# A change to a kernel

A Trainium2 kernel in Tile. Each change is traced through the code before it is run; then its result is given, and at the end why.

## The inputs

From the reference program:

~~~python
D_MODEL = 1024
BATCH = 1
SEQ = 256
DEPTH = 1
N_META = 16
BLOCK = 128
PAD_FRONT = BLOCK - N_META
N_HEADS = 8
QK_NOPE = 64
QK_ROPE = 32
V_DIM = 64
Q_LORA = 256
KV_LORA = 128
ROPE_THETA = 10000.0
ATTN_SCALE = (QK_NOPE + QK_ROPE) ** -0.5
ATTN_WIDTH = N_HEADS * V_DIM
CONV_DIM = 512
CONV_GROUPS = 8
CONV_W = 3
MIX_WIDTH = ATTN_WIDTH + CONV_DIM
IN_COLS = Q_LORA + KV_LORA + QK_ROPE + 3 * CONV_DIM
SPLITS = [Q_LORA, Q_LORA + KV_LORA, Q_LORA + KV_LORA + QK_ROPE,
          Q_LORA + KV_LORA + QK_ROPE + CONV_DIM, Q_LORA + KV_LORA + QK_ROPE + 2 * CONV_DIM]
N_GROUPS = 4
EXPERTS_PER_GROUP = 8
N_EXPERTS = N_GROUPS * EXPERTS_PER_GROUP
TOP_K = 2
D_FF = 256
EPS = 1e-6
NEG_INF = -1e30
CHUNK = 64
Q_BLOCK = 128
DA_HEADS = 4
DA_HEAD_DIM = 64
DA_V_DIM = 2 * DA_HEAD_DIM
DA_WIDTH = DA_HEADS * DA_V_DIM
ALIBI_MAX = 8.0
RET_HEADS = 4
RET_QK_DIM = 64
RET_V_DIM = 128
RET_WIDTH = RET_HEADS * RET_V_DIM
MIX_WIDTH_2 = DA_WIDTH + RET_WIDTH
DA_V_COLS = DA_WIDTH
def setup_inputs(seed=0):
    out = dict(first_inputs(seed))
    for name, value in second_inputs(seed + 1).items():
        if name != "x":
            out[name + "_2"] = value
    return out
def setup_inputs(seed=0):
    import zlib
    import numpy as np
    out = dict(_drawn_inputs(seed))
    spreads = {}
    factors = {'b_group_router': 3.972,
     'attn_norm_g_2': 2.908,
     'da_lambda_q2_2': 7.501,
     'da_lambda_k2_2': 5.629,
     'da_subln_g_2': 7.81,
     'ffn_norm_g_2': 3.974,
     'router_group_b_2': 8.0,
     'router_expert_b_2': 8.0,
     'final_norm_g_2': 8.045,
     'da_lambda_q1_2': 8.0}
    for name, (base, spread) in spreads.items():
        noise = np.random.default_rng([zlib.crc32(name.encode()), seed]).standard_normal(out[name].shape)
        drawn = base * np.exp(spread * noise) if base else spread * noise
        out[name] = __import__('jax').numpy.asarray(drawn.astype(out[name].dtype))
    for name, factor in factors.items():
        out[name] = (out[name] * factor).astype(out[name].dtype)
    return out
~~~

## The kernel

This version passes the check below. Parts that the changes do not touch are left out, as marked.

~~~python
import collections
import itertools
import math
from contextlib import ExitStack
import numpy as np
import concourse.bass as bass
import concourse.tile as tile
from concourse import mybir
from concourse._compat import with_exitstack
F32 = mybir.dt.float32
F32R = mybir.dt.float32r
BF = mybir.dt.bfloat16
I32 = mybir.dt.int32
# ... lines 14 to 19 left out
T = 256
NM = 16
TA = T + NM
# ... lines 23 to 26 left out
CH = 2048
# ... lines 28 to 30 left out
def _consts():
    p = np.arange(128)
    c = {}
    c["ident"] = np.eye(128)
    c["iota"] = np.broadcast_to(np.arange(256), (128, 256))
    c["pslot"] = p[:, None] + 128.0 * np.arange(16)[None, :]
    c["eoff"] = np.broadcast_to(float(CAP[1]) * np.arange(32), (128, 32))
    c["gid"] = np.broadcast_to(np.arange(32) // 8, (128, 32))
    c["before"] = (p[:, None] < p[None, :]).astype(float)
    c["tri"] = np.where(p[None, :] <= p[:, None], 0.0, NEG)
    c["freq"] = np.broadcast_to(
        (np.float32(1.0) / np.power(np.float32(10000.0), np.arange(0, 32, 2, dtype=np.float32) / np.float32(32))),
        (128, 16))
    c["mpos"] = (p - 16.0)[:, None]
    dist = np.abs(p[:, None] - p[None, :]).astype(float)
    dist = np.where(p[None, :] // 64 <= p[:, None] // 64, dist, 1e32)
    c["dist"] = np.concatenate([128.0 + p[:, None] - p[None, :], dist], 1)
    c["heads"] = (p[:, None] // 16 == np.arange(512)[None, :] // 64).astype(float)
    rel = np.arange(256)[None, :] - p[:, None]
    for h in range(4):
        g = math.log1p(-2.0 ** (-5.0 - h))
        c[f"dec{h}"] = np.where(rel >= 0, np.exp(g * np.maximum(rel, 0)), 0.0)
    return {k: np.ascontiguousarray(v, np.float32) for k, v in c.items()}
# ... lines 54 to 63 left out
def layout(i):
    f = {k: np.asarray(v) for k, v in i.items()}
    g = lambda n: f[n][0]
    o = {}
    o["x"] = f["x"][0]
    o["meta"] = f["meta_tokens"]
    kt = lambda w: w.reshape(-1, 128, w.shape[1]).transpose(1, 0, 2)
    o["xt"] = kt(o["x"].T).reshape(128, 2, 1024).transpose(1, 0, 2)
    o["mt"] = kt(o["meta"].T).reshape(128, 128)
    w = g("w_in")
    o["wa"] = kt(w[:, :ZA]).reshape(128, 2, 4 * ZA).transpose(1, 0, 2)
    cv = kt(w[:, ZA:]).reshape(128, 8, 3, 4, 128)
    cv = cv.transpose(2, 3, 0, 1, 4)[[1, 2, 0]].reshape(3, 2, 2, 128, 1024)
    o["wc"] = cv.transpose(0, 1, 3, 2, 4).reshape(6, 128, CH)
    ukv = g("w_ukv").reshape(128, 8, 2, 64).transpose(0, 2, 1, 3).reshape(128, 1024)
    o["wuq"] = kt(g("w_uq")).reshape(128, -1)
    o["wukv"] = ukv
    o["wo"] = kt(g("w_out")).reshape(128, 4, CH).transpose(1, 0, 2)
    o["sgu"] = np.concatenate([kt(g("w_sh_gate")), kt(g("w_sh_up"))], 2).reshape(128, 2, CH).transpose(1, 0, 2)
    o["sd"] = kt(g("w_sh_down")).reshape(128, 2048)
# ... lines 84 to 91 stand in the diff
    last = g("expert_w_down_2")[30:].reshape(2, 4, 128, 4, 256).transpose(3, 2, 1, 0, 4)
    o["dn2"] = np.concatenate([o["dn2"][:-1], last.reshape(1, 4, 128, CH)], 0)
    w = kt(g("w_in_2"))
    nat = lambda a: w[:, :, a:a + 512].reshape(128, 2, CH).transpose(1, 0, 2)
    tr = lambda a: w[:, :, a:a + 512].reshape(128, 8, 2, 2, 128).transpose(2, 0, 3, 1, 4).reshape(2, 128, CH)
    o["wi2"] = np.stack([nat(1024), tr(0), tr(512), nat(2560), tr(1536), nat(2048)])
    o["wo2"] = kt(g("w_out_2")).reshape(128, 4, CH).transpose(1, 0, 2)
    o["wr"] = np.stack([np.concatenate([kt(g(a)), np.zeros((128, 8, 4), np.float32), kt(g(b))], 2).reshape(128, 320)
                        for a, b in (("w_group_router", "w_expert_router"),
                                     ("router_group_w_2", "router_expert_w_2"))])
    o["pmg"] = g("post_mix_norm")
    col = lambda v, n: v.reshape(n, 128).T
    row = lambda v: np.broadcast_to(v.reshape(1, -1), (128, v.size))
    pad = np.full((128, 4), NEG, np.float32)
    sm = {
        "qn": col(g("q_norm"), 2), "kvn": col(g("kv_norm"), 1), "aon": col(g("attn_out_norm"), 4),
        "con": col(g("conv_out_norm"), 4), "cw": g("conv_w").reshape(3, 4, 128).transpose(2, 1, 0).reshape(128, 12),
        "pmn": col(g("pre_mix_norm"), 8), "sub": col(g("da_subln_g_2"), 1),
        "gn1": col(g("pre_ffn_norm"), 8), "gn2": col(g("ffn_norm_g_2"), 8),
        "an2": col(g("attn_norm_g_2"), 8), "pf": col(g("post_ffn_norm"), 8), "fin": col(f["final_norm_g_2"], 8),
        "br1": np.concatenate([row(g("b_group_router")), pad, row(g("b_expert_router"))], 1),
        "br2": np.concatenate([row(g("router_group_b_2")), pad, row(g("router_expert_b_2"))], 1),
    }
    o["lam"] = np.concatenate([row(g(f"da_lambda_{n}_2")) for n in ("q1", "k1", "q2", "k2")], 1)
    o["small"] = np.concatenate([sm[n] for n, _ in SMALL], 1)
    cs = _consts()
    for n, grp in enumerate(CONST_GROUPS):
        o[f"c{n}"] = np.concatenate([cs[k] for k in grp], 1)
    pos = np.ascontiguousarray(f["positions"].reshape(2, 128).T.astype(np.int32)).view(np.float32)
    o["c0"] = np.concatenate([o["c0"], o.pop("small"), pos], 1)
    o["c2"] = np.concatenate([o["c2"], o.pop("lam")], 1)
    return {k: np.ascontiguousarray(v) for k, v in o.items()}
# ... lines 124 to 131 left out
def plan():
    def experts(n):
        units = CAP[n] // 4
        for p in range(units):
            early = n == 2 and p == units - 1
            if early:
                yield from ((f"dn{n}", p - 1, j) for j in range(4))
            yield from ((f"gu{n}", p, j) for j in range(8))
            if p and not early:
                yield from ((f"dn{n}", p - 1, j) for j in range(4))
            if n == 1 and p == 2:
                yield ("sd",)
        yield from ((f"dn{n}", units - 1, j) for j in range(4))
    yield from (("wa", 0), ("wa", 1), *[("wc", j) for j in range(4)], ("wuq",), ("wukv",), ("wc", 4), ("wc", 5))
    yield from (("wo", 2), ("wo", 3), ("wo", 0), ("wo", 1), ("pmg",), ("sgu", 0), ("sgu", 1))
    yield from experts(1)
    yield from (("wi2", i, j) for i in range(3) for j in range(2))
    yield ("c2",)
    yield from (("wi2", i, j) for i in range(3, 6) for j in range(2))
    yield from (("wo2", j) for j in range(4))
    yield from experts(2)
def steps(work, n=100, other=()):
    work, other = iter(work), iter(other)
    for _ in itertools.islice(work, n):
        next(other, None)
class Builder:
    def __init__(self, ctx, tc, a, out, trace=None):
        self.ctx, self.tc, self.nc, self.a, self.out = ctx, tc, tc.nc, a, out
        self.P = ctx.enter_context(tc.tile_pool(name="keep", bufs=1))
        self.S = ctx.enter_context(tc.tile_pool(name="slots", bufs=1))
        self.empty = collections.deque(range(NSLOT))
# ... lines 163 to 169 stand in the diff
        cs = {k: v.shape[1] for k, v in _consts().items()}
        self.coff = [_offsets([(k, cs[k]) for k in grp]) for grp in CONST_GROUPS]
        self.soff, self.sn = _offsets(SMALL)
    def phase(self, i, j=0):
        self.spare = SPARE[i][j]
    def note(self, *event):
        if not self.quiet:
            self.events.append((self.spare, *event))
    def take(self, shape, name, dt):
        if not self.trace:
            return Nothing()
        i = self.empty.popleft()
        t = self.S.tile(shape, dt, name=name, tag=f"s{i}")
        self.held[id(t)] = (i, t)
        return t
    def slot(self, shape, name, dt=F32):
        self.note("take")
        return self.take(shape, name, dt)
    def free(self, *tiles):
        for t in tiles:
            self.note("free")
            if self.trace:
                self.empty.append(self.held.pop(id(t))[0])
        self.ahead()
    def fits(self):
        e, n = len(self.empty) - 1, self.loaded + 1
        for spare, kind, *key in self.trace[len(self.events):]:
            if kind == "load":
                need = max(0, self.order[tuple(key)] + 1 - n)
                e, n = e - need, n + need
            else:
                e += 1 if kind == "free" else -1
            if e < spare:
                return False
        return True
    def ahead(self):
        if self.trace and not self.quiet:
            while self.empty and self.loaded < len(self.loads) and self.fits():
                self.load()
    def load(self):
        key = self.loads[self.loaded]
# ... lines 211 to 219 stand in the diff
            return [bass.AP(tensor=r.tensor, offset=r.offset, ap=[[0, 128], [1, D]]), self.a["wr"][0]]
        if key[0] == "wa":
            return [self.a["wa"][key[1]][:, e * 832:e * 832 + 832] for e in range(2)]
        if key == ("dn2", 15, 3):
            return [self.a["dn2"][15, 3][:, e * 1024:e * 1024 + 1024] for e in range(2)]
        ap = self.a[key[0]]
        for i in key[1:]:
            ap = ap[i]
        return [ap]
    def chunk(self, *key):
        self.note("load", *key)
        if not self.trace:
            return Nothing()
        while key not in self.ready:
            self.load()
        return self.ready.pop(key)
    def bank(self):
        return self.ps.tile([128, 512], F32, name="bank")
    def tmp(self, shape, name, dt=F32, bufs=1):
        return self.T.tile(shape, dt, name=name, bufs=bufs)
    def split(self, *keys):
        self.splits = collections.deque((key, e) for key in keys for e in range(2))
    def prepare(self, n=1, eng=None):
        for _ in range(min(n, len(self.splits))):
            key, e = self.splits.popleft()
            if e == 0:
                self.raw = self.chunk(*key)
            raw, w = self.raw[:, e * 1024:e * 1024 + 1024], self.slot([128, 2, CH // 2], "w", F32R)
            self.nc.scalar.activation(w[:, 0], raw, AF.Copy)
            (eng or (self.nc.vector, self.nc.gpsimd)[e]).tensor_tensor(w[:, 1], raw, w[:, 0].bitcast(F32),
                                                                      op=OP.subtract)
            if e:
                self.free(self.raw)
            self.parts.append(w)
    def part(self, ahead=1, eng=None):
        if not self.parts:
            self.prepare()
        w = self.parts.popleft()
        self.prepare(ahead, eng)
        return w
# ... lines 260 to 265 left out
        PE = self.nc.tensor
        PE.matmul(out, x[0], w[0], start=start, stop=False)
        PE.matmul(out, x[0], w[1], start=False, stop=False)
        PE.matmul(out, x[1], w[0], start=False, stop=stop)
# ... lines 270 to 287 left out
    def setup(self):
# ... lines 289 to 297 left out
        self.small, self.pos = c0[:, w:w + self.sn], c0[:, w + self.sn:].bitcast(I32)
# ... lines 299 to 321 left out
        V = self.nc.vector
# ... lines 323 to 335 left out
    def mixer1(self):
        nc, s = self.nc, self.s
        V, A, PE = nc.vector, nc.scalar, nc.tensor
# ... lines 339 to 342 left out
        def sub(shape):
            n = int(np.prod(shape[1:]))
            v = gen[:shape[0], off[0]:off[0] + n]
            off[0] += n
            if len(shape) == 2:
                return v
            names = "abcd"[:len(shape) - 1]
            return v.rearrange(f"p ({' '.join(names)}) -> p {' '.join(names)}",
                               **{c: d for c, d in zip(names[1:], shape[2:])})
# ... lines 352 to 358 left out
        xt = self.slot([128, 8, T], "xt")
        nc.scalar.dma_start(cT[:, 128:256], self.a["mt"])
        raw = {}
        for j in range(2):
            nc.sync.dma_start(xt[:, 4 * j:4 * j + 4].rearrange("p k t -> p (k t)"), self.a["xt"][j])
            raw[j] = self.chunk("wa", j)
# ... lines 365 to 370 left out
        def split_wa(j, e):
            if e == 0:
                wat.append(raw[j])
# ... lines 374 to 377 left out
            wa.append(w)
# ... lines 379 to 398 left out
        for x, y in ((xp[0], xp[1]), (xh[7][:, None], xl[7][:, None])):
            n, x, y = x.shape[1], x[:, :, 0:2], y[:, :, 0:2]
# ... lines 401 to 410 left out
        for j, x in ((0, h[:, 0]), (2, meta)):
            n = x.shape[0]
# ... lines 413 to 426 left out
        V.tensor_scalar(posf, posf, 16.0, None, op0=OP.add)
# ... lines 428 to 433 left out
        V.tensor_scalar(nn, nn, big, None, op0=OP.add)
        V.tensor_scalar(nn, nn, -big, None, op0=OP.add)
        p1 = 6.28125
        p2 = float(np.float32(int((2 * math.pi - p1) * 2 ** 21) / 2.0 ** 21))
# ... lines 438 to 493 left out
        def conv(i, done, then=(), between=()):
            for m in range(4):
                if m in then:
                    then[m]()
                w = self.part()
# ... lines 499 to 504 left out
                done(m, p[:, :258])
# ... lines 506 to 512 left out
        def gated(m, p):
            V.tensor_tensor(u[:, m], p, u[:, m], op=OP.mult)
            A.activation(y[:, m], u[:, m, 0:T], AF.Copy, scale=cw[:, 3 * m:3 * m + 1])
            for j in (1, 2):
                V.scalar_tensor_tensor(y[:, m], u[:, m, j:j + T], cw[:, 3 * m + j:3 * m + j + 1], y[:, m],
# ... lines 518 to 533 left out
        for j in range(2):
            for t in range(2):
                PE.transpose(pq[:, j * T + t * 128:j * T + t * 128 + 128], cn[:, t, j * 128:j * 128 + 128], id_)
        for j in range(2):
            V.tensor_scalar(cqT[:, j], pq[:, j * T:j * T + T], s["qn"][:, j:j + 1], None, op0=OP.mult)
        kT = [self.slot([96, 4, TA], "kT"), self.slot([96, 4, TA], "kT")]
        pr = bank()
        PE.transpose(pr[:32, 0:NM], kr[:NM, 2], id_[:NM, :NM])
        for t in range(2):
            PE.transpose(pr[:32, NM + t * 128:NM + t * 128 + 128], kr[:, t], id_)
        for e in range(2):
            V.tensor_copy(kT[e][64:96], pr[:32, None, :TA].to_broadcast([32, 4, TA]))
# ... lines 546 to 548 left out
        wuq = self.chunk("wuq")
        wq = wuq[:, 0:1536].rearrange("p (k c) -> p k c", c=768)
        for t in range(2):
            for e in range(2):
# ... lines 553 to 556 left out
                A.activation(q[:, t, 4 * e:4 * e + 4], p[:, :384].rearrange("p (a b) -> p a b", b=96), AF.Copy,
                             scale=float(np.float32((64 + 32) ** -0.5)))
        self.free(wuq)
        wkv = self.chunk("wukv")
# ... lines 561 to 577 left out
        qT = self.slot([96, 8, T], "qT")
# ... lines 579 to 586 left out
        mc = self.slot([128, 2, 4, T], "mc", F32R)
# ... lines 588 to 605 left out
        w = [self.part(0) for _ in range(2)]
# ... lines 607 to 637 left out
        g1 = self.chunk("pmg")
# ... lines 639 to 642 left out
        def feat_rstd(r=None):
# ... lines 644 to 646 left out
            if r is None:
                return self.rms(p[:, 0:2], 2, 512)
            q = tot[:, T:T + 2]
# ... lines 650 to 681 left out
        w = [self.part(0), self.part(0)]
# ... lines 683 to 702 left out
        ma = self.slot([128, 2, 4, T], "ma", F32R)
# ... lines 704 to 708 left out
        w = [self.part() for _ in range(4)]
# ... lines 710 to 755 left out
        moe.logits(1, done=False)
# ... lines 757 to 794 left out
    def mixer2(self):
        nc, s = self.nc, self.s
        V, A, PE = nc.vector, nc.scalar, nc.tensor
# ... lines 798 to 801 left out
        xT = [self.slot([128, 8, T], "xT", F32R) for _ in range(2)]
# ... lines 803 to 835 left out
        cube = lambda t, o, *d: t[:, o:o + int(np.prod(d))].rearrange(
            f"p ({' '.join('abcd'[:len(d)])}) -> p {' '.join('abcd'[:len(d)])}", **dict(zip("bcd", d[1:])))
        krT, rb, lj = cube(misc, 0, 2, T), misc[:, 512:768], misc[:, 768:832]
        nmx, sm, ssh = cube(misc, 832, 2, 4, 2), cube(misc, 848, 2, 4, 2), cube(misc, 864, 2, 2, 4)
        v, kT, aT1 = cube(vk, 0, 2, 512), cube(vk, 1024, 4, T), cube(vk, 1024, 2, 4, 128)
# ... lines 841 to 848 left out
        def nat(out, f, between=None):
            p = [bank(), bank()]
            for i in range(4):
                w = self.part()
# ... lines 853 to 863 left out
        def tra(done, eng=None):
            for m in range(4):
                w = self.part(1, eng if m > 1 else None)
                c = w.rearrange("p s (k c) -> p s k c", k=8)
                p = bank()
                for k in range(8):
                    self.mm3(p[:, :T], (c[:, 0, k], c[:, 1, k]), [x[:, k] for x in xT], k == 0, k == 7)
                done(m, p[:, :T])
# ... lines 872 to 875 left out
        qz = self.slot([128, 4, 2, T], "qz")
# ... lines 877 to 880 left out
        A.activation(rb, p[:, 0:T], AF.Copy)
# ... lines 882 to 891 left out
        P0, qrz, gs, vr = cube(pq, 0, 4, 2, 128), cube(pq, 1024, 2, 2, T), cube(misc, 1024, 2, 512), cube(pq, 0, 2, 512)
        zero(qrz)
        c2 = self.chunk("c2")
# ... lines 895 to 921 left out
        s0, s1, aT0 = cube(st, 0, 4, T), cube(st, 1024, 4, 128), cube(st, 1536, 1, 4, 128)
# ... lines 923 to 948 left out
        for m in range(2):
            p = bank()
            q = bank()
            for e in range(2):
                PE.matmul(p[:, e * T:e * T + T], krT[:, m, 0:128], qrz[:, m, e], start=True, stop=True)
                PE.matmul(q[:, e * 128:e * 128 + 128], krT[:, m, 128:256], qrz[:, m, e, 128:256], start=True,
                          stop=True)
            for e in range(2):
                d = k2[f"dec{2 * m + e}"]
                V.tensor_tensor(s0[:, 2 * m + e], p[:, e * T:e * T + T], d, op=OP.mult)
# ... lines 959 to 990 left out
        mT = [self.slot([128, 8, T], "mT", F32R) for _ in range(2)]
# ... lines 992 to 1008 left out
        for k in range(2):
            w = self.part()
# ... lines 1011 to 1015 left out
        for k in (2, 3):
            w[k] = self.part()
# ... lines 1018 to 1025 left out
        def ended(t, e):
# ... lines 1027 to 1029 left out
        for k in range(4, 8):
            w[k] = self.part()
        ended(0, 0)
        ended(0, 1)
# ... lines 1034 to 1047 left out
        ended(1, 1)
# ... lines 1049 to 1051 left out
        moe.logits(1, done=False)
# ... lines 1053 to 1078 left out
        nc, V, A = self.nc, self.nc.vector, self.nc.scalar
# ... lines 1080 to 1093 left out
class MoE:
    def __init__(self, b, n, wr=None):
        self.b, self.n = b, n
        self.FW = 256 if n == 1 else 512
        self.C = CAP[n]
        self.X = 128 // self.C
        self.U = 32 // self.X
        self.eoff = b.k["eoff"]
        self.FC = self.FW // 128
        self.xT = b.slot([128, 8, T], "xT")
# ... lines 1104 to 1106 left out
        if n == 2:
            wr = self.Rc[:, 0:320]
            b.nc.scalar.dma_start(wr, b.a["wr"][1])
        self.wr = wr.rearrange("p (k c) -> p k c", c=40)
        self.pl = b.bank()
        self.pr = b.bank()
        self.ss, self.r = b.norms()
        self.lg = self.part(2, 40)
        self.mk, self.el, self.ov = (self.Wc[:, i * 64:i * 64 + 64].rearrange("p (t e) -> p t e", t=2)
                                     for i in range(3))
        self.M = self.part(2, 2, 32)
        self.rank = self.part(2, 32)
        self.g8 = self.part(2, 8)
        self.top = self.part(2, 8)
        self.gi = self.part(2, 8).bitcast(U32)
        self.idx = self.part(2, 8).bitcast(U32)
        self.Mb = self.part(2, 16).bitcast(BF)
        self.slot = self.part(2, 2)
        self.sgs = self.part(self.U, 2, 2)
        self.rs = self.part(2)
        self.G = [b.GS[:, 0:256 * i].rearrange("p (t s) -> p t s", t=2) for i in (1, 2)]
        self.pb = []
    def part(self, *shape):
        n = int(np.prod(shape))
        v = self.misc[:, self.off:self.off + n]
        self.off += n
        if len(shape) == 1:
            return v
        names = "abc"[:len(shape)]
        return v.rearrange(f"p ({' '.join(names)}) -> p {' '.join(names)}", **dict(zip(names[1:], shape[1:])))
    def squares(self, t, halves=(0, 1)):
        self.b.squares(self.ss, self.b.h, t, halves)
    def root(self, t):
        self.b.root(self.r, self.ss, slice(t, t + 1))
    def turn(self, t, halves=(0, 1)):
        b = self.b
        g = b.s[f"gn{self.n}"]
        for j in halves:
            p = b.bank()
            for k in range(4):
                b.nc.tensor.transpose(p[:, k * 128:k * 128 + 128],
                                      b.h[:, t, (4 * j + k) * 128:(4 * j + k) * 128 + 128], b.k["ident"])
            b.nc.vector.tensor_tensor(self.xT[:, 4 * j:4 * j + 4, t * 128:t * 128 + 128],
                                      p.rearrange("p (k t) -> p k t", t=128),
                                      g[:, 4 * j:4 * j + 4, None].to_broadcast([128, 4, 128]), op=OP.mult)
    def logits(self, t, done=True):
# ... lines 1153 to 1156 left out
        if done:
# ... lines 1158 to 1163 left out
        b, V = self.b, self.b.nc.vector
# ... lines 1165 to 1175 left out
    def ranked(self, t):
        b, PE = self.b, self.b.nc.tensor
        R = self.pr[:, t * 32:t * 32 + 32]
        PE.matmul(R, b.onesb, b.ehalf, start=True, stop=False)
# ... lines 1180 to 1182 left out
    def place(self, t):
        V, R, ov = self.b.nc.vector, self.pr[:, t * 32:t * 32 + 32], self.ov[:, t]
        yield V.scalar_tensor_tensor(ov, R, float(-self.C), self.eoff, op0=OP.add, op1=OP.is_ge)
        yield V.scalar_tensor_tensor(ov, ov, 1e6, R, op0=OP.mult, op1=OP.add)
# ... lines 1187 to 1199 left out
    def collect(self, t, two=False):
        b, G = self.b, self.G[two]
        if two:
            if t == 0:
                self.pb = [b.bank() for _ in range(4)]
            for k in range(8):
                for i in range(2):
                    b.nc.tensor.matmul(self.pb[k // 2][:, k % 2 * 256:k % 2 * 256 + 256],
# ... lines 1208 to 1210 left out
        if t == 0:
            self.pb = [b.bank(), b.bank()]
        for k in range(8):
            b.nc.tensor.matmul(self.pb[k // 4][:, k % 4 * 128:k % 4 * 128 + 128], b.h[:, t, k * 128:k * 128 + 128],
                               G[:, t].bitcast(F32), start=t == 0 and k % 4 == 0, stop=t == 1 and k % 4 == 3)
    def onehot(self, t, s, two=False):
        V, io = self.b.nc.vector, self.b.k["iota"]
# ... lines 1218 to 1221 left out
    def shared_in(self, t, ks):
        b = self.b
        if t + ks[0] == 0:
            self.sgu = [b.chunk("sgu", j) for j in range(2)]
# ... lines 1226 to 1236 left out
    def shared_out(self):
        b = self.b
        sd = b.chunk("sd")
        hT = self.hids[:, 2:4, 256:512]
        for t in range(2):
            p = b.bank()
            for f in range(2):
                b.nc.tensor.transpose(p[:, f * 128:f * 128 + 128], self.hids[:, t, 256 + f * 128:384 + f * 128],
                                      b.k["ident"])
            b.nc.scalar.activation(hT[:, t], p[:, 0:256], AF.Copy)
        for t in range(2):
            for e in range(2):
                p = b.bank()
                for f in range(2):
                    b.nc.tensor.matmul(p, hT[:, t, f * 128:f * 128 + 128],
                                       sd[:, f * D + e * 512:f * D + e * 512 + 512], start=f == 0, stop=f == 1)
                o = self.acc[:, t, e * 512:e * 512 + 512]
                b.nc.vector.tensor_tensor(o, o, p, op=OP.add)
        b.free(sd)
    def weights(self):
        b = self.b
        V, A, PE = b.nc.vector, b.nc.scalar, b.nc.tensor
        for t in range(2):
# ... lines 1260 to 1265 stand in the diff
        V.tensor_copy(self.cnt, cnt)
        ngm, gs, gw, dv, ev = (self.part(2) for _ in range(5))
        eq = self.mk[:, 0, 0:8].rearrange("p (t g) -> p t g", t=2)
        wt = self.part(2, 2)
        V.tensor_scalar(ngm, self.g8[:, :, 0], -1.0, None, op0=OP.mult)
        V.tensor_tensor(dv, self.top[:, :, 1], self.top[:, :, 0], op=OP.subtract)
        A.activation(ev, dv, AF.Exp)
        for t in range(2):
            A.activation(eq[:, t], self.lg[:, t, 0:4], AF.Exp, bias=ngm[:, t:t + 1], accum_out=gs[:, t:t + 1])
        V.tensor_tensor(gw, gs, ev, op=OP.mult)
        V.tensor_tensor(gw, gs, gw, op=OP.add)
        V.reciprocal(wt[:, :, 0], gw)
        V.tensor_tensor(wt[:, :, 1], wt[:, :, 0], ev, op=OP.mult)
        self.wt = wt
    def run(self, after):
        b, n = self.b, self.n
        nc, tc, a = b.nc, b.tc, b.a
        V, A, PE = nc.vector, nc.scalar, nc.tensor
        id_, kc, bank, tmp = b.k["ident"], b.k, b.bank, b.tmp
        FW, FC, C, X, U = self.FW, self.FC, self.C, self.X, self.U
        fpc = CH // (X * 512)
        self.hids, self.acc = b.slot([128, 4, 512], "hids"), None
        hids, rs = self.hids, self.rs
        x2 = b.slot([128, 2, 8, 128], "xe")
        Rc, Wc, E, M, rank, slot = self.Rc, self.Wc, self.E, self.M, self.rank, self.slot
        def slots(again):
            prod = E[:, 0:128].rearrange("p (t a e) -> p t a e", a=2, e=32)
            b0, b1 = (E[:, i * 64 + 128:i * 64 + 192].rearrange("p (t e) -> p t e", e=32) for i in range(2))
            V.tensor_scalar(b0, rank, float(C), 1e6, op0=OP.is_ge, op1=OP.mult)
# ... lines 1295 to 1301 left out
            V.tensor_tensor(self.sgs, slot[:, None].to_broadcast([128, U, 2, 2]),
                            self.eoff[:, ::X, None, None].to_broadcast([128, U, 2, 2]), op=OP.subtract)
        def slot_rows(src, dst):
            p = bank()
            for t in range(2):
                for e in range(2):
                    b.spread(p[:, e * T + t * 128:e * T + t * 128 + 128], src[:, t, e:e + 1])
# ... lines 1309 to 1312 left out
        def gather(u, x2, two):
            xe = x2[:, u % 2]
            if two and u % 2:
                return xe
            if not self.pb:
                for t in range(2):
                    self.collect(t, two)
            if two:
                for j in range(4):
                    p, gain = self.pb.pop(0), b.s[f"gn{n}"]
# ... lines 1323 to 1327 left out
                        V.tensor_tensor(x2[:, :, 2 * j:2 * j + 2].rearrange("p u k s -> p k u s"),
                                        p.rearrange("p (k u s) -> p k u s", k=2, u=2),
                                        gain[:, 2 * j:2 * j + 2, None, None].to_broadcast([128, 2, 2, 128]),
                                        op=OP.mult)
                return xe
            for j in range(2):
                p = self.pb.pop(0)
                gain = b.s[f"gn{n}"][:, 4 * j:4 * j + 4]
                if j:
                    for k in range(4):
                        A.activation(xe[:, 4 + k], p[:, k * 128:k * 128 + 128], AF.Copy, scale=gain[:, k:k + 1])
                else:
                    V.tensor_tensor(xe[:, 0:4], p.rearrange("p (k s) -> p k s", s=128),
                                    gain[:, :, None].to_broadcast([128, 4, 128]), op=OP.mult)
            p = bank()
            for t in range(2):
                PE.matmul(p[:, 0:1], self.G[0][:, t].bitcast(F32), self.r[:, t:t + 1], start=t == 0, stop=t == 1)
            V.tensor_copy(rs[:, u % 2:u % 2 + 1], p[:, 0:1])
            return xe
# ... lines 1347 to 1353 stand in the diff
                    for e in range(X):
                        PE.matmul(g[i][e * C:e * C + C], xe[:, k, e * C:e * C + C],
                                  c[:, e, i * 512:i * 512 + 512], start=k == 0, stop=k == 7)
                done(ck)
            if two:
                hid = hids[:, 0]
                A.activation(hid, g[0], AF.Silu)
                V.tensor_tensor(hid, g[1], hid, op=OP.mult)
                return hid
            hid = hids[:, pp if n == 1 else 0, :FW]
            up = g[0][:, 256:512] if FW == 256 else g[1]
            A.activation(hid, g[0][:, :FW], AF.Silu, scale=rs[:, pp:pp + 1])
            V.scalar_tensor_tensor(hid, up, rs[:, pp:pp + 1], hid, op0=OP.mult, op1=OP.mult)
            return hid
        def hid_t(hid, pair):
            hT = hids[:, 2 + pair % 2 if n == 1 else 2, :FW]
            p = bank()
            for f in range(FC):
                PE.transpose(p[:, f * 128:f * 128 + 128], hid[:, f * 128:f * 128 + 128], id_)
            A.activation(hT, p[:, :FW], AF.Copy)
            return hT
        def quarters(hT, load, done, S, ys, wc, last):
            def put(q, half):
                t = 256 * (q % 2)
                o = ys[:, half, q // 2, t:t + 256]
                if half:
                    V.scalar_tensor_tensor(o, y[q], wc, ys[:, 0, q // 2, t:t + 256].bitcast(F32),
# ... lines 1381 to 1384 left out
            for q in range(4):
                ck = load("dn2", U - 1, q)
                c = ck.rearrange("p (f e d) -> p f e d", e=X, d=256)
                y.append(bank()[:, 0:256])
                for f in range(4):
                    if last and f == 2 and q == 3:
                        last(2, S, ys)
                    for e in range(X):
                        o = f * 128 + e * C
                        PE.matmul(y[q][e * C:e * C + C], hT[:, o:o + C], c[:, f, e], start=f == 0, stop=f == 3)
                done(ck)
                put(q, 0)
                put(q, 1)
                if last and 0 < q < 3:
                    last(q - 1, S, ys)
            if last:
                last(3, S, ys)
        def down(pair, hT, load, done, last=None):
            S = b.GS[:, 256:512] if n == 1 else b.GS[:, 512:768]
            wc = tmp([128, 1], "wc", bufs=2)
            pc = kc["pslot"][:, pair:pair + 1]
            V.scalar_tensor_tensor(E, Rc, pc, Wc, op0=OP.is_equal, op1=OP.mult, accum_out=wc)
            V.tensor_scalar(E[:, 0:T], Rc[:, 0:T], pc, None, op0=OP.is_equal)
            V.scalar_tensor_tensor(S, Rc[:, T:2 * T], pc, E[:, 0:T], op0=OP.is_equal, op1=OP.add)
            ys = b.slot([128, 2, 2, 512], "ys", F32R)
            if n == 2 and pair == U - 1:
                quarters(hT, load, done, S, ys, wc, last)
# ... lines 1412 to 1418 stand in the diff
                    c = ck.rearrange("p (f e d) -> p f e d", e=X, d=512)
                    for f in range(fpc):
                        for e in range(X):
                            o = (fpc * q + f) * 128 + e * C
                            PE.matmul(y[e * C:e * C + C], hT[:, o:o + C], c[:, f, e],
                                      start=q + f == 0, stop=fpc * q + f == FC - 1)
                    done(ck)
                A.activation(ys[:, 0, i], y, AF.Copy, scale=wc)
                V.scalar_tensor_tensor(ys[:, 1, i], y, wc, ys[:, 0, i].bitcast(F32), op0=OP.mult, op1=OP.subtract)
            return S, ys
        def scatter(S, ys, halves=(0, 1)):
            new = self.acc is None
            if new:
                self.acc = b.slot([128, 2, D], "acc")
            for e in halves:
                ps = [bank(), bank()]
                for i in range(2):
                    for t in range(2):
                        PE.matmul(ps[t], S[:, t * 128:t * 128 + 128], ys[:, i, e], start=i == 0, stop=i == 1)
                for t, p in enumerate(ps):
                    sl = slice(e * 512, e * 512 + 512)
                    o = self.acc[:, t, sl]
                    if new and n == 1:
                        V.tensor_copy(o, p)
                    else:
                        V.tensor_tensor(o, b.h[:, t, sl] if new else o, p, op=OP.add)
                if e:
                    b.free(ys)
        def experts(load, done, x2, main=False):
            two = lambda u: n == 2 and (not main or u >= PAIRS)
            xe = gather(0, x2, two(0))
            if main:
                self.weights()
            hT = None
            for p in range(U):
                if main and n == 2 and p == PAIRS - 1:
                    self.halves()
                if p < U - 1 and not (two(p + 1) and (p + 1) % 2):
                    onehot(p + 1, two(p + 1))
                early = n == 2 and p == U - 1
                if early:
                    scatter(*down(p - 1, hT, load, done))
                    if main:
                        after(-1)
                hid = gate_up(xe, p, load, done, two(p))
                if p == U - 1 and main and not early:
                    after(-1)
                if p == 0 and main:
                    slot_rows(slot, Rc)
                    slot_rows(self.wt, Wc)
                if main and n == 1 and p == 0:
                    self.shared_in(0, range(4, 8))
                    self.shared_in(1, range(8))
                if p and not early:
                    st = down(p - 1, hT, load, done)
                if p < U - 1:
                    xe = gather(p + 1, x2, two(p + 1))
                hT = hid_t(hid, p)
                if p and not early:
                    scatter(*st)
                if main and n == 1 and p == 2:
                    self.shared_out()
                if main and p == U - 5:
                    overflow()
            return hT
        def overflow():
            own = [b.slot([128, CH], "own") for _ in range(6)]
            b.quiet = True
            empty, b.empty = b.empty, collections.deque(b.held.pop(id(t))[0] for t in own if b.trace)
            ov = [b.slot([128, CH], "over") for _ in range(2)]
            keep = b.slot([128, 4, 512], "keep")
            xo = b.slot([128, 2, 8, 128], "xo")
            loads = [0]
            def load_over(name, *at):
                t = ov[loads[0] % 2]
                loads[0] += 1
                nc.gpsimd.dma_start(t, a[name][at])
                return t
            over = nc.values_load(self.cnt[0:1, 0:1], min_val=0, max_val=T)
            held = 3 if n == 1 else 2
            with tc.If(over > C, preferred_fallthrough_block=False):
                V.tensor_copy(keep[:, 3, :FW], hids[:, held, :FW])
                V.tensor_copy(keep[:, 2, 0:2], rs)
                with tc.For_i(0, T // C - 1, 1):
                    V.tensor_scalar(rank, rank, float(-C), None, op0=OP.add)
# ... lines 1504 to 1511 stand in the diff
                V.tensor_copy(hids[:, held, :FW], keep[:, 3, :FW])
                V.tensor_copy(rs, keep[:, 2, 0:2])
            b.free(*ov, keep, xo)
            b.empty, own = empty, b.empty
            b.quiet = False
            for i in range(6):
                b.note("free")
            b.empty.extend(own)
            b.ahead()
        hT = experts(b.chunk, b.free, x2, True)
        def half(S, ys):
            scatter(S, ys, (0,))
            after(0)
        def quarter(q, S, ys):
            p, sl = bank(), slice(q * 256, q * 256 + 256)
            for t in range(2):
                for i in range(2):
                    PE.matmul(p[:, t * 256:t * 256 + 256], S[:, t * 128:t * 128 + 128],
                              ys[:, i, q // 2, q % 2 * 256:q % 2 * 256 + 256], start=i == 0, stop=i == 1)
            for t in range(2):
                V.tensor_tensor(self.acc[:, t, sl], self.acc[:, t, sl], p[:, t * 256:t * 256 + 256], op=OP.add)
            after(q)
        S, ys = down(U - 1, hT, b.chunk, b.free, half if n == 1 else quarter)
        if n == 1:
            scatter(S, ys, (1,))
            after(1)
        else:
            b.free(ys)
        b.free(x2, self.misc, hids, *(self.hh if n == 2 else ()))
def build(b):
    b.setup()
    moe = b.mixer1()
    b.phase(1)
    moe.run(b.between(moe))
    moe = b.mixer2()
    b.phase(3)
    moe.run(b.ending(moe))
    b.final()
@with_exitstack
def body(ctx, nc, tc, a, out):
    dry = Builder(Nothing(), Nothing(), Nothing(), Nothing())
    build(dry)
    b = Builder(ctx, tc, a, out, dry.events)
    ctx.enter_context(tc.manual_schedule())
    build(b)
def kernel(**inputs):
    import concourse.bacc as _bacc
    from concourse.bass_utils import run_bass_kernel_spmd as _run
    nc = _bacc.Bacc("TRN2", target_bir_lowering=False, num_devices=1, dynamic_dma_scratch_size=1024)
    arrays, a = {}, {}
    for name, v in layout(inputs).items():
        arrays[f"in_{name}_dram"] = v
        a[name] = nc.dram_tensor(f"in_{name}_dram", v.shape, mybir.dt.from_np(v.dtype), kind="ExternalInput").ap()
    out = nc.dram_tensor("out_0_dram", (T, D), F32, kind="ExternalOutput").ap()
# ... lines 1566 to 1568 left out
    return r.results[0]["out_0_dram"].reshape(1, T, D)
~~~

## The check

Each version is built for the chip and then run in the instruction-level simulator with its race detector on. The run must end, and the outputs must be finite and agree with the reference within bounds. A version can fail by a data race, a semaphore race, a deadlock, NaN or inf, wrong values, a read of memory that it has not written, or a refusal by the build. The simulator fills memory that was never written with NaN and refuses most reads of bytes that still belong to an earlier tile. Tile gives a tile its slot at its first write; tiles of one tag take their slots in the order in which the code first writes them, while other ready work may be reordered; a deadlock over slots is found when the kernel is built. The race detector takes semaphore waits and drains, with what follows from them, as order. Queue order serves between TensorE's matmuls and transposes, except in the row-tile case below; on another engine it does not order a compute instruction's write after an earlier compute instruction's read, whatever the distance. It also counts as data races, when nothing orders them, two engines on one PSUM bank and 32-partition quadrant, reads included; two matmuls from different row tiles of one tiling mode into one bank and quadrant; and two Pool instructions in which different Q7 cores both read or both write the same 16 partitions, the cores being counted from each operand's start partition. A wait on an engine's compute instruction covers its earlier compute instructions. Most reads of SBUF or PSUM bytes last written under another tensor's name are refused, padding included.

## Change 1, to the kernel above

~~~diff
--- before.py
+++ after.py
@@ -84,8 +84,12 @@
     def experts(n, wg, wu, wd):
         x, fw = 128 // CAP[n], wg.shape[2]
         fc = CH // (x * 512)
-        gu = np.concatenate([wg, wu], 2).reshape(32 // x, x, 8, 128, 2 * fw).transpose(0, 2, 3, 1, 4)
-        dn = wd.reshape(32 // x, x, fw // (128 * fc), fc, 128, 2, 512).transpose(0, 5, 2, 4, 3, 1, 6)
+        if n == 2:
+            gu = np.concatenate([wg, wu], 2).reshape(16, 2, 4, 2, 128, 1024).transpose(0, 2, 1, 4, 3, 5)
+            dn = wd.reshape(16, 2, 4, 128, 2, 512).transpose(0, 4, 1, 3, 2, 5)
+        else:
+            gu = np.concatenate([wg, wu], 2).reshape(32 // x, x, 8, 128, 2 * fw).transpose(0, 2, 3, 1, 4)
+            dn = wd.reshape(32 // x, x, fw // (128 * fc), fc, 128, 2, 512).transpose(0, 5, 2, 4, 3, 1, 6)
         o[f"gu{n}"], o[f"dn{n}"] = gu.reshape(-1, 8, 128, CH), dn.reshape(-1, 4, 128, CH)
     experts(1, g("w_gate"), g("w_up"), g("w_down"))
     experts(2, g("expert_w_gate_2"), g("expert_w_up_2"), g("expert_w_down_2"))
@@ -163,7 +167,7 @@
         self.held, self.ready, self.parts = {}, {}, collections.deque()
         self.loads = list(plan())
         self.order = {k: i for i, k in enumerate(self.loads)}
-        self.loaded = 0
+        self.loaded, self.counts, self.loads_of = 0, None, {}
         self.trace, self.events, self.quiet, self.spare = trace, [], False, 0
         self.T = ctx.enter_context(tc.tile_pool(name="temps", bufs=2))
         self.ps = ctx.enter_context(tc.tile_pool(name="banks", bufs=8, space=PSUM))
@@ -211,9 +215,18 @@
         self.loaded += 1
         t = self.ready[key] = self.take([128, CH], "chunk", F32)
         o = 0
+        some = self.some(key)
         for ap in self.source(key):
-            self.nc.sync.dma_start(t[:, o:o + ap.shape[-1]], ap)
+            self.nc.sync.dma_start(t[:, o:o + ap.shape[-1]], ap, **some)
             o += ap.shape[-1]
+    def some(self, key):
+        if not self.counts or key[0] not in ("gu2", "dn2") or key[:2] == ("dn2", 15):
+            return {}
+        e = 2 * key[1] + key[2] % 2
+        if e not in self.loads_of:
+            self.loads_of[e] = self.nc.values_load(self.counts[0:1, e:e + 1], engines=[mybir.EngineType.SP],
+                                                   min_val=0, max_val=T)
+        return {"cond": self.loads_of[e] > 0}
     def source(self, key):
         if key[0] == "pmg":
             r = self.a["pmg"]
@@ -1260,6 +1273,11 @@
             PE.matmul(self.pr[:, 64:96], b.onesb, self.Mb[:, t], start=t == 0, stop=t == 1)
         V.tensor_tensor(self.sgs, self.slot[:, None].to_broadcast([128, self.U, 2, 2]),
                         self.eoff[:, ::self.X, None, None].to_broadcast([128, self.U, 2, 2]), op=OP.subtract)
+        if self.n == 2:
+            counts = self.part(32).bitcast(I32)
+            V.tensor_copy(counts, self.pr[:, 64:96])
+            if b.trace:
+                b.counts = counts
         cnt = self.part(1)
         V.tensor_reduce(cnt, self.pr[:, 64:96], axis=AX.X, op=OP.max)
         self.cnt = self.part(1).bitcast(I32)
@@ -1347,7 +1365,16 @@
         def gate_up(xe, pair, load, done, two):
             g = [bank() for _ in range(FW // 256)]
             pp = pair % 2
-            for k in range(8):
+            for k in range(0, 8 if n == 2 else 0, 2):
+                cs = [load(f"gu{n}", pair, k + e) for e in range(2)]
+                for kk in range(2):
+                    for i in range(2):
+                        for e in range(2):
+                            PE.matmul(g[i][e * C:e * C + C], xe[:, k + kk, e * C:e * C + C],
+                                      cs[e][:, kk * 1024 + i * 512:kk * 1024 + i * 512 + 512],
+                                      start=k + kk == 0, stop=k + kk == 7)
+                done(*cs)
+            for k in range(8 if n == 1 else 0):
                 ck = load(f"gu{n}", pair, k)
                 c = ck.rearrange("p (e f) -> p e f", f=2 * FW)
                 for i in range(FW // 256):
@@ -1412,7 +1439,14 @@
                 return S, ys
             for i in range(2):
                 y = bank()
-                for q in range(2):
+                if n == 2:
+                    cs = [load(f"dn{n}", pair, 2 * i + e) for e in range(2)]
+                    for f in range(4):
+                        for e in range(2):
+                            PE.matmul(y[e * C:e * C + C], hT[:, f * 128 + e * C:f * 128 + e * C + C],
+                                      cs[e][:, f * 512:f * 512 + 512], start=f == 0, stop=f == 3)
+                    done(*cs)
+                for q in range(2 if n == 1 else 0):
                     ck = load(f"dn{n}", pair, 2 * i + q)
                     if last and i and q:
                         last(S, ys)
@@ -1504,8 +1538,8 @@
                     slots(True)
                     slot_rows(slot, Rc)
                     onehot(0, n == 2)
-                    hT = experts(load_over, lambda ck: None, xo)
-                    scatter(*down(U - 1, hT, load_over, lambda ck: None))
+                    hT = experts(load_over, lambda *ck: None, xo)
+                    scatter(*down(U - 1, hT, load_over, lambda *ck: None))
                 V.tensor_scalar(rank, rank, float(T - C), None, op0=OP.add)
                 slots(False)
                 slot_rows(slot, Rc)
~~~

### Trace

**Step 1. Hunks.**
- `layout.experts`: for n=2, `gu` and `dn` are regrouped so that each chunk holds one expert. The result shapes stay `(-1, 8, 128, CH)` and `(-1, 4, 128, CH)`.
- `Builder.__init__`: adds `counts = None` and `loads_of = {}`.
- `load` and `some`: chunk DMAs of `gu2` and `dn2` (except unit 15 of `dn2`) get `cond`, from a `values_load` on SP of `counts[0:1, e:e+1]`. These DMAs write tiles of tags `s{i}`.
- `weights`: a new `part(32)` of `misc`, written by VectorE from PSUM `pr[:, 64:96]`.
- `gate_up`: a new n=2 loop with two chunks live, into banks `g[0]` and `g[1]`.
- `down`: a new n=2 branch with two chunks live, into bank `y`.
- `overflow`: the no-op `done` takes several arguments.

**Step 2. Constants for n=2.** `FW = 512` and `FC = 4`. The key `("dn2", 15, 3)` and `units = CAP[n] // 4` give 16 units, so `CAP[2] = 64`, C=64, X=2, U=16 and `fpc = 2048 // 1024 = 2`. This agrees with the 16 in the new reshapes.

**Step 3. Does the `gu2` layout match its reader?** The concatenated weight is (32, 1024, 1024), reshaped to (u, e, kp, kk, p, f) = (16, 2, 4, 2, 128, 1024) and transposed to (u, kp, e, p, kk, f). Chunk j = 2·kp + e holds columns kk·1024 + f.
- At k=0 the reader loads j=0,1 and uses `xe[:, 0]` and `xe[:, 1]`.
- At k=4 it loads j=4,5 (kp=2) and uses feature tiles 4 and 5.
- At k=6 it loads j=6,7. The last slice is 1024+512 to 2048 = CH.

Feature tile 2·kp + kk equals `k + kk`, and i=0 is gate, i=1 is up. The indices match.

**Step 4. Does the `dn2` layout match?** `wd` (32, 512, 1024) becomes (u, e, f, p, i, d), then (u, i, e, p, f, d). Chunk j = 2i + e has columns f·512 + d. The reader takes `2 * i + e` and `cs[e][:, f * 512:f * 512 + 512]` against `hT[:, f * 128 + e * C:...]`, the same offset as the old `(fpc * q + f) * 128 + e * C`. Unit 15 is replaced by `last`, whose chunks mix both experts for `quarters`, and `some` exempts it.

**Step 5. PSUM flags.** Expert 0 writes partitions 0 to 63 (quadrants 0, 1) and expert 1 writes 64 to 127 (quadrants 2, 3). The Trainium skill, "PSUM — Partial Sum Buffer", states that `first_mm` clears only the written quadrants of the bank. The second `start=True` therefore leaves the first group's bits alone. Both matmuls contract over 128 partitions, so they are column tiles and no row-tile conflict arises. `k + kk == 0` and `== 7` bound each group, as do `f == 0` and `f == 3`.

**Step 6. Load order and slots.** `plan` yields j in ascending order, and the new loops consume (0,1), (2,3) and so on in that order. `free(*tiles)` releases both chunks. Use in the new loops rises by one chunk, and `fits` replays the dry trace, which carries the new events. `NSLOT` and `SPARE` are left out, so no total can be formed. In `overflow`, `load_over` alternates `ov[0]` and `ov[1]`. `cs[0]` and `cs[1]` are consecutive loads, so they land on distinct tiles. These loads carry no `cond`.

**Step 7. The `counts` tile.** `pr[:, 64:96]` holds per-expert totals from `onesb` times `Mb[:, t]`, accumulated over t=0,1. The copy and the following `tensor_reduce` are both VectorE reads of that bank, so no second engine reads it. The 4-byte output goes to SBUF. `part(32)` moves `off` by 32 columns; the size of `misc` is left out. `b.counts` is set after the copy is traced, so each `values_load` follows its writer in program order. `misc` is freed at the end of `run`, after the last conditional load has been traced.

**Step 8. Which loads become conditional?** `weights()` runs in `experts` just after `gather(0, ...)`. Chunks prefetched before that see `counts` as None and load always. After it, key ("gu2", p, j) maps to e = 2p + j%2. For example ("gu2", 7, 3) gives 15, ("gu2", 15, 7) gives 31 and ("dn2", 14, 2) gives 28. All lie within 32 columns and match steps 3 and 4. Up to 32 values stay cached in `loads_of` on SP, each reused from the unit's `gu2` loads to its `dn2` loads. On the register limit the Trainium skill does not say.

**Step 9. What does TensorE read when a count is 0?** `take` makes a fresh tile named "chunk" on tag `s{i}`. Its only writer is `dma_start(t[:, o:o + ...], ap, **some)`. The readers in `gate_up` and `down` are unconditional: `cs[e][:, kk * 1024 + ...]` is the moving operand for both e, whatever the count. With `cond` false the DMA moves nothing, and the slot's bytes are those of its previous tenant, such as an earlier chunk, `w` or `ys`. No memset or other write is added. Zero columns in `xe` would cancel finite stale weights, and `wc` is 0 for empty slots, so the arithmetic could survive. The check, however, refuses most reads of bytes that belong to an earlier tile, before any value matters. By layer 2 the slots have rotated through many tiles, so stale data is the case met, not NaN fill.

**Step 10. Does a count of 0 occur?** 256 tokens with top-2 give 512 assignments over 32 experts, a mean of 16. The inputs scale `router_group_b_2` and `router_expert_b_2` by 8.0, which skews the routing towards fixed groups and experts. They also scale `ffn_norm_g_2` by 3.974, which enlarges the token-dependent logits and spreads the routing. The base scales of biases and router weights are not printed, so an empty expert cannot be shown by count. With the bias raised twice as much as the signal, at least one empty expert among the roughly 30 conditional ones is likely. If none is empty, every DMA runs and steps 3 to 6 give the right result.

**Step 11. Completion of a skipped DMA.** The matmuls wait on the chunk DMA's semaphore. How a skipped DMA meets that wait, the Trainium skill does not say. No hang follows from the printed lines.

**Step 12. Weighing.** The layouts, indices, PSUM flags and overflow buffers close in steps 3 to 7. One fault follows from the printed lines: a chunk whose only write is skipped is still read by the `gate_up` matmul of that expert. It depends on the data, and the skewed router makes it likely. A build refusal over registers or `misc` space would come earlier but rests on unseen lines. The forecast is a refused read of a slot still holding an earlier tile's data, at the first `gu2` chunk of the first empty expert loaded after `weights()`.

Verdict before the run: it reads memory that it has not written, or goes out of bounds (chance of passing: 36 in 100).

### Result

The version read memory that it had not written, or went out of bounds.

~~~text
RuntimeError: Attempt to read data for sbuf tensor chunk_8650 (id: 532) accessed memory that's potentially conflicting with
  - chunk_6388 (line 186, id: 474)
~~~

## Trying a fix

Step 9 found this: `chunk_8650` is the tile whose conditional DMA was skipped, and `chunk_6388` (id 474, made at line 186) is its slot's previous tenant. The repair writes all `CH` columns under the new name before that DMA, in `load`, the only conditional place.

~~~diff
--- before.py
+++ after.py
@@ -217,4 +217,6 @@
         o = 0
         some = self.some(key)
+        if some:
+            self.nc.gpsimd.memset(t[:, 0:CH], 0.0)
         for ap in self.source(key):
             self.nc.sync.dma_start(t[:, o:o + ap.shape[-1]], ap, **some)
~~~

Every conditional chunk is now written in full before its DMA, so an empty expert multiplies zero rows of `hT` and zero columns of `xe` by finite zeros. No tile, slot or register is added. The memset waits only on work traced earlier, so no cycle arises. What remains is whether order from the memset through a skipped DMA to the matmul is kept, and whether later conditional loads hide another fault. Chance of passing: 80 in 100.

The patched version passed the check.

The run confirms the cure: no refused read, race or wrong value is left with the `cond` in place; the patched version was not run on a chip. A skipped chunk now holds finite zeros. The empty expert's zero operands are columns in `hT` too, `hT[:, f * 128 + e * C:f * 128 + e * C + C]`, and not rows as written above. The patch adds work: Pool writes all `CH` columns even for experts with tokens, and SP's DMA must wait for that write. `load` holds the only conditional DMA printed, so no other place needs mending.

## Why change 1 failed

The rule is the check's: most reads of bytes last written under an earlier tile, a matmul's here, are refused, whatever the arithmetic would make of them. Before the change the same `dma_start` in `load` carried no `cond`, so each chunk was written under its own name before any matmul read it.

On a chip, finite leftovers of the slot's earlier tenant would likely cancel against the empty expert's zero operands, while an inf or NaN would not; the printed code does not settle which occurs (not run).

The trace in hindsight. Step 9 decided it, and the repair rests on it alone.

Step 10 rested on a guess about routing; the refusal, which goes away when only the memset is added, shows that at least one conditional DMA was skipped, so an empty expert occurred. Step 8 is too wide where it has each value reused: the values of experts 30 and 31 are not reused for `dn2` loads, since `some` exempts unit 15 of `dn2`, and `gu2` chunks loaded while `counts` is None use no value. Steps 6, 7, 8 and 11 left open `NSLOT`, the size of `misc`, SP registers and the wait on a skipped DMA. The kernel was built and ran, which closes the space and register doubts, and the patched version ran to its end with every matmul that waits on a conditional DMA. It keeps the layouts, indices and PSUM flags of steps 3 to 5 and gave values within bounds, which supports those steps. Step 12's first `gu2` chunk is unconfirmed, since the message gives no key.

To carry over. When a DMA gains a run-time `cond`, check whether its destination is a freshly allocated tile with no other writer and whether its readers run unconditionally. Where the check would refuse the read, such a skip needs either readers that are skipped with it, or a tile written under the same name before they read it, with data that leaves the result right, here finite values that meet zero operands.
